# A change to a kernel

A Trainium2 kernel in raw Bass. Each change is traced through the code before it is run; then its result is given, and at the end why.

## The inputs

From the reference program:

~~~python
D_MODEL = 1024
BATCH = 1
SEQ = 512
DEPTH = 1
DEC_BATCH = 8
DEC_SEQ = 1
PAST_LEN = 4096
PAGE_SIZE = 128
MLSTM_HEADS = 4
MLSTM_WIDTH = D_MODEL
MLSTM_HEAD_DIM = MLSTM_WIDTH // MLSTM_HEADS
CHUNK = 128
S5_WIDTH = D_MODEL // 2
S5_GROUP = 16
S5_GROUPS = S5_WIDTH // S5_GROUP
S5_STATE = 64
D_FF = -(-(8 * D_MODEL) // (3 * 256)) * 256
P_TOTAL = 4 * MLSTM_WIDTH + 2 * MLSTM_HEADS + S5_WIDTH + 2 * D_MODEL
EPS = 1e-6
kernel_name = "mlstm_s5_gated_hybrid_step"
~~~

The reference program's inputs, by name, type and shape:

~~~text
x_prompt: float32 [1, 512, 1024]
x_sample: float32 [8, 1, 1024]
state_mlstm_C: float32 [1, 8, 4, 256, 256]
state_mlstm_n: float32 [1, 8, 4, 256]
state_mlstm_m: float32 [1, 8, 4]
state_s5_re: float32 [1, 8, 32, 64]
state_s5_im: float32 [1, 8, 32, 64]
norm_mix_g: float32 [1, 1024]
w_in: float32 [1, 1024, 6664]
b_in: float32 [1, 6664]
mlstm_norm_g: float32 [1, 1024]
w_a: float32 [1, 1024, 1024]
s5_A_re: float32 [1, 32, 64]
s5_A_im: float32 [1, 32, 64]
s5_log_dt: float32 [1, 32]
s5_B_re: float32 [1, 32, 64, 16]
s5_B_im: float32 [1, 32, 64, 16]
s5_C_re: float32 [1, 32, 16, 64]
s5_C_im: float32 [1, 32, 16, 64]
s5_D: float32 [1, 512]
w_glu: float32 [1, 512, 512]
b_glu: float32 [1, 512]
w_b: float32 [1, 512, 1024]
w_out: float32 [1, 1024, 1024]
norm_ffn_g: float32 [1, 1024]
w_ff1: float32 [1, 1024, 2816]
w_ff3: float32 [1, 1024, 2816]
w_ff2: float32 [1, 2816, 1024]
norm_final_g: float32 [1024]
~~~

## The kernel

This version passes the check below. Parts that the changes do not touch are left out, as marked.

~~~python
from contextlib import ExitStack
import concourse.bass as bass
from concourse import mybir
F32 = mybir.dt.float32
F32R = mybir.dt.float32r
ALU = mybir.AluOpType
ACT = mybir.ActivationFunctionType
P = 128
D = 1024
KC = D // P
SEQ, NS = 512, 8
T = SEQ + NS
HALVES = ((0, 256), (256, 264))
H, DH = 4, 256
NE = DH // P
SC = SEQ // P
# ... lines 17 to 21 left out
NCOL = 1 + NB + NS
# ... lines 23 to 39 left out
for _name, _n in (("bias", 7), ("skip", 1), ("norm_g", 2), ("acol", SC), ("samp", 24),
# ... lines 41 to 87 left out
        self.eng, self.sem, self.n, self.base, self.coef, self.i = eng, sem, 0, 0, 0, None
# ... lines 89 to 93 left out
    def add(self, ins):
        ins.then_inc(self.sem, 1)
        self.n += 1
# ... lines 97 to 101 left out
def build(nc, wst, xt, small, apar, vbias, c0, y_o, cp_o, mp_o, s5p_o, cs_o, ns_o, ms_o, s5s_o):
    v_scr = nc.dram_tensor("v_scratch", (NS, DH), F32, kind="Internal").ap()
# ... lines 104 to 106 left out
    with ctx:
        def sem(name):
            return ctx.enter_context(nc.semaphore(name))
# ... lines 110 to 123 left out
        ones = sb("ones", [P, P])
# ... lines 125 to 150 left out
        S = sb("s5_state", [P, 2, PAIRS, NCOL])
# ... lines 152 to 154 left out
        pt = [sb(f"pool_tmp{k}", [P, 4 * P]) for k in range(2)]
# ... lines 156 to 158 left out
        Wt = sb("attn_weights", [P, SC, SEQ])
        KS = sb("k_scaled", [P, SC, DH])
        V = sb("V", [P, SC, DH + 1], pad=256)
        assert cursor[0] - at_wt >= 4 * KC * T
        at_kt = cursor[0]
        kT = sb("kT", [P, NE, T])
        qT = sb("qT", [P, NE, T])
        vb = sb("v_bias", [P, DH])
        at_os = cursor[0]
        oS = sb("o_gate", [P, NE, T])
        HO = sb("head_h", [P, NE, T])
        emt = sb("exp_minus_m", [P, SEQ])
        CO = sb("c_prompt_out", [P, NE, DH + 1])
        spl = sb("sample_small", [P, 5, NE * NS])
        st = sb("s5_sample_tmp", [P, 2, 2 * PAIRS * NS])
        wk4 = sb("wk_columns", [P, SC])
        m_out = sb("m_out", [H, 1 + NS])
        a_tile = sb("abar_tile", [P, 2, 3, 64 + PAIRS])
        at_cs = cursor[0]
        CS = sb("c_samples", [P, NS, NE, DH])
        at_vb = cursor[0]
        BAQ = sb("b_abar_by_step", [P, PAIRS, 2, 2, P])
        UQ = sb("u_by_step", [P, PAIRS, 2, NB + NS])
        assert cursor[0] <= nc.sbuf_usable_end, (cursor[0], nc.sbuf_usable_end)
        Wf = Wt[:].rearrange("p a b -> p (a b)")
        vB = sb("v_spread", [P, NS, DH], at=at_wt)
        den_mag = S1[:].rearrange("p a b c -> p (a b c)")
        HQ = Wf[:, 0:NE * T].rearrange("p (e t) -> p e t", e=NE)
        rs = Wf[:, NE * T:(NE + 1) * T]
        def smv(name):
# ... lines 189 to 194 stand in the diff
        s0 = smv("s0").rearrange("p (c g b) -> p c g b", c=2, b=NS)
        n0 = smv("n0").rearrange("p (h d b) -> p h d b", h=H, d=NE)
        BR, BI = smv("b_re"), smv("b_im")
        CR, CI = smv("c_re"), smv("c_im")
        X = sb("x_tokens", [P, KC, T], at=at_cs)
        gt = [sb(f"gate_tmp{k}", [H, T], at=at_wt + 4 * T * k) for k in range(5)]
        on4 = sb("gate_ones", [H, SEQ], at=at_wt + 4 * T * 5)
        xg = [sb(f"x_scaled{k}", [P, T], at=at_wt + 2112 * (2 + k)) for k in range(2)]
        rx = sb("x_rstd", [P, T], at=at_wt + 2112 * 4)
        par = sb("a_params", [P, 3, 272], at=at_os)
        tp = [sb(f"s5_setup{k}", [P, 272], at=at_os + 3328 + 1088 * k) for k in range(7)]
        tb = [sb(f"bbar_tmp{k}", [P, 512], at=at_ba + 2048 * k) for k in range(4)]
        tb2 = [sb(f"bbar_tmp_b{k}", [P, 512], at=at_vb + 2048 * k) for k in range(4)]
        sel = sb("sel_rows", [H, H, P], at=at_wt + 4 * T * 5 + 2048)
        r24 = sb("sample_gates", [H, 24], at=at_wt + 4 * T * 5 + 4096)
        av = gt[2][:, 0:SEQ]
        HAf = sb("heads_out", [P, KC - NE, T], at=at_kt + 4 * 4 * T + 4 * KC * T)
        X1 = sb("x_residual", [P, KC, T], at=at_wt)
        sg = sb("glu_out", [P, 4, T], at=at_wt)
        YH = sb("s5_high", [P, 4, T], F32R, at=at_wt + 4 * 4 * T)
        YL = sb("s5_low", [P, 4, T], F32R, at=at_vb)
        SG = sb("first_gates", [P, 4, T], at=at_kt)
        HAH = sb("heads_high", [P, KC, T], F32R, at=at_small)
        Y2H = sb("y2_high", [P, 4, T], F32R, at=at_small + 4 * KC * T)
        Y2L = sb("y2_low", [P, 4, T], F32R, at=at_small + 4 * KC * T + 4 * 4 * T)
        at_mh = at_small + 2 * 4 * KC * T
        assert at_mh + 4 * KC * T <= at_s1
# ... lines 222 to 242 left out
        Q = ctx.enter_context(nc.psum_tensor("Q", [P, 4, 512], F32))
# ... lines 244 to 249 left out
            return A if g == 1 or m >= 3 else B
        x_in = [sem(f"x_in{k}") for k in range(4)]
        gb_in, par_in, sm_in = sem("gb_in"), sem("par_in"), sem("sm_in")
        w_in = [sem(f"w_in{s}") for s in range(RING)]
        w_hi, w_lo = sem("w_hi"), sem("w_lo")
        unit_done = sem("unit_done")
        sq_ready, sq_added, sq_summed, uq_clear, packed = sem("sq_ready"), sem("sq_added"), sem("sq_summed"), sem("uq_clear"), sem("packed")
        hp_ready, baq_dve, scan_known = sem("hp_ready"), sem("baq_dve"), sem("scan_known")
        rx_root, xg_ready, hh_ready, hl_ready = sem("rx_root"), sem("xg_ready"), sem("hh_ready"), sem("hl_ready")
        consts, rows_in, fexp, fln, gates_ready = sem("consts"), sem("rows_in"), sem("fexp"), sem("fln"), sem("gates_ready")
        r24_raw, r24_ready, cols_done, cols_used = sem("r24_raw"), sem("r24_ready"), sem("cols_done"), sem("cols_used")
        s5_dt, s5_arg, s5_mag, s5_ang, s5_trig = sem("s5_dt"), sem("s5_arg"), sem("s5_mag"), sem("s5_ang"), sem("s5_trig")
        s5_den, s5_rden, s5_params = sem("s5_den"), sem("s5_rden"), sem("s5_params")
        pow_ready, f_ready, bbar_ready = sem("pow_ready"), sem("f_ready"), sem("bbar_ready")
        dve_own, act_own, pool_own = sem("dve_own"), sem("act_own"), sem("pool_own")
        u_ready, k0_ready, k1_ready, q0_ready, q1_ready = (sem(n) for n in ("u_ready", "k0_ready", "k1_ready", "q0_ready", "q1_ready"))
        built_ba, baq_act, uq_ready = sem("built_ba"), sem("baq_act"), sem("uq_ready")
        built, ca_built, ca_ready = sem("built"), sem("ca_built"), sem("ca_ready")
        conv_done, conv_used = sem("conv_done"), sem("conv_used")
        x_done = sem("x_done")
        x_used = sem("x_used")
        scanned = sem("scanned")
        mb_out, mb_first, mb_in, exp_ready, w_ready = (sem(n) for n in ("mb_out", "mb_first", "mb_in", "exp_ready", "w_ready"))
        vb_in, v_ready = sem("vb_in"), sem("v_ready")
        scores_done, s_ready = sem("scores_done"), sem("s_ready")
        o0_ready, o1_ready = sem("o0_ready"), sem("o1_ready")
        num_done, den_abs, h_ready, qn_ready = sem("num_done"), sem("den_abs"), sem("h_ready"), sem("qn_ready")
        kt_done, ks_ready, c_done, co_ready = sem("kt_done"), sem("ks_ready"), sem("c_done"), sem("co_ready")
# ... lines 278 to 284 stand in the diff
        small_out, ha_in, x1_in = sem("small_out"), sem("ha_in"), sem("x1_in")
        hah_ready, hal_ready = sem("hah_ready"), sem("hal_ready")
        yh_ready, yl_ready, glu_sig, y2h_ready, y2_raw, y2_ready = (sem(n) for n in ("yh_ready", "yl_ready", "glu_sig", "y2h_ready", "y2_raw", "y2_ready"))
        gate_ready, mix_used, mix_raw, mh_ready, ml_ready, curb = (sem(n) for n in ("gate_ready", "mix_used", "mix_raw", "mh_ready", "ml_ready", "curb"))
        x1_half, ffb_half = sem("x1_half"), sem("ffb_half")
        x1_ready, fsq_ready, fsq_added, fsq_summed, xs_ready, xfh_ready, xfl_ready = (sem(n) for n in ("x1_ready", "fsq_ready", "fsq_added", "fsq_summed", "xs_ready", "xfh_ready", "xfl_ready"))
        fr_root, fr_ready = sem("fr_root"), sem("fr_ready")
        ffa_ready, ffa_silu, ffb_ready, hid_raw, hidh_ready, hidl_ready = (sem(n) for n in ("ffa_ready", "ffa_silu", "ffb_ready", "hid_raw", "hidh_ready", "hidl_ready"))
        x2_ready, xsq2, x2_added, fin_root, y_ready, y_out = (sem(n) for n in ("x2_ready", "xsq2", "x2_added", "fin_root", "y_ready", "y_out"))
        block = ctx.enter_context(nc.Block())
        def bcast(ap, axis, shape):
            return ap.unsqueeze(axis).broadcast_to(shape)
        def step_rows(jj, q):
            return BA[32 * jj:32 * jj + 32, 3 - q:L:4, :, :].rearrange("p k c n -> p c k n")
        @block.sync
        def _(sp):
            for k in range(4):
                sp.dma_start(X[:, 2 * k:2 * k + 2, :], xt[:, 2 * k:2 * k + 2, :]).then_inc(x_in[k], 16)
            def load(n, unit=None):
                unit = n.val() if unit is None else unit
                sp.dma_start(raw[n.slot()][:], wst[bass.ds(unit, 1)].rearrange("a p n -> (a p) n")).then_inc(w_in[n.slot()], 16)
            for n in range(RING):
                load(At(n))
            with sp.Fori(1, FIRST_FILL // RING) as i:
                for s in range(RING):
                    sp.wait_ge(w_lo, RING * i + s - RING + 1)
                    load(At(s, RING, i))
# ... lines 312 to 319 left out
        def _(act):
# ... lines 321 to 406 left out
            def body(h):
# ... lines 408 to 421 left out
                def scale_cs():
                    act.wait_ge(c_in, 16 * h + 16)
                    for b in range(NS):
# ... lines 425 to 439 left out
                for j in range(SC):
                    last = act.activation(Wt[:, j, P * j:SEQ], MB[:, 0, P * j:SEQ], ACT.Exp,
                                          bias=par_of(h, "acol")[:, j:j + 1], scale=-1.0)
                last.then_inc(exp_ready, 1)
                after(n.plus(5))
                if h >= 1:
                    spread(2)
                after(n.plus(6))
                if h >= 1:
                    spread(3).then_inc(baq_act, 1)
                act.wait_ge(v_ready, h + 1)
                act.dma_start(v_scr, vS[P - NS:P, :]).then_inc(vs_out, 16)
                if h == 0:
                    scale_cs()
                else:
                    gelu(h - 1)
                    act.wait_ge(y_done, h)
                    pad_ca()
                act.wait_ge(unit_done, n.val(1, 8))
                act.activation(oS[:, 0, 0:256], G[:, B, 0:256], ACT.Sigmoid, bias=par_of(h, "bias")[:, 5:6])
                act.activation(oS[:, 0, 256:T], G[:, B + 1, 0:264], ACT.Sigmoid, bias=par_of(h, "bias")[:, 5:6]).then_inc(o0_ready, 1)
                high(n.plus(7 + RING))
                if h == 0:
                    act.wait_ge(built_ba, 1)
                    act.wait_ge(bbar_ready, 1)
                    spread(0)
                    spread(1).then_inc(baq_act, 1)
# ... lines 467 to 473 stand in the diff
                act.dma_start(vB[:].rearrange("p b e -> p (b e)"), v_scr.rearrange("b e -> (b e)").partition_broadcast(P)).then_inc(vb_spread, 16)
                act.wait_ge(kt_done, h + 1)
                act.wait_ge(s_ready, h + 1)
                for j in range(SC):
                    last = copy(KS[:, j, :], G[:, B + j // 2, 256 * (j % 2):256 * (j % 2) + 256], scale=wk4[:, j:j + 1])
                last.then_inc(ks_ready, 1)
                act.wait_ge(unit_done, n.val(1, 9))
                act.activation(oS[:, 1, 0:256], G[:, A, 0:256], ACT.Sigmoid, bias=par_of(h, "bias")[:, 6:7])
                act.activation(oS[:, 1, 256:T], G[:, A + 1, 0:264], ACT.Sigmoid, bias=par_of(h, "bias")[:, 6:7]).then_inc(o1_ready, 1)
                high(n.plus(8 + RING))
                if h == 0:
                    pad_ca()
                act.wait_ge(conv_done, h + 1)
                for jj in range(PAIRS):
                    r = slice(32 * jj, 32 * jj + 32)
                    last = copy(Kb[r, :, r], Q[r, 3, 0:256].rearrange("p (d c) -> p d c", d=L))
                last.then_inc(conv_used, 1)
                act.wait_ge(x_done, h + 1)
                for c in range(2):
                    last = copy(S[:, c, :, 1:NCOL].rearrange("p (b j) n -> p b j n", b=2),
                                G[:, B:B + 2, 0:288].rearrange("p b (j c n) -> p b j c n", j=2, c=2)[:, :, :, c, :])
                last.then_inc(x_used, 1)
                act.wait_ge(c_done, h + 1)
                if h >= 1:
                    act.wait_ge(co_out, 16 * h)
                for d in range(NE):
                    last = copy(CO[:, d, :], G[:, A + d, 0:DH + 1])
# ... lines 501 to 515 left out
                act.activation(HQ, HO[:], ACT.Square).then_inc(hq_ready, 1)
# ... lines 517 to 523 left out
                act.wait_ge(rms_done, h + 1)
                act.activation(rs[:, 0:SEQ], Q[:, 0, :], ACT.Sqrt, bias=eps[:, 0:1], scale=1.0 / DH)
                act.activation(rs[:, SEQ:T], Q[:, 2, 0:NS], ACT.Sqrt, bias=eps[:, 0:1], scale=1.0 / DH).then_inc(rms_root, 1)
# ... lines 527 to 589 left out
        def _(pool):
# ... lines 591 to 594 left out
            def add(o, a, b):
                own.do(tt(o, a, b, ALU.add))
# ... lines 597 to 653 left out
            def scan_powers():
                chain = p0[:, 0:32 * LEVELS].rearrange("p (l c x) -> p l c x", c=2, x=16)
# ... lines 656 to 679 left out
            def build_ba(i):
                for c, src in enumerate((BR, BI)):
                    own.do(pool.tensor_copy(BA[:, 0, c, :], src[:, 64 * i:64 * i + 64]))
                for lev, w in enumerate((1, 2, 4)):
# ... lines 684 to 687 left out
                    f0, f1 = (x[:, 0:P * w].rearrange("p (k n) -> p k n", n=64) for x in (p0, p1))
                    g0, g1 = (x[:, 0:P * w].rearrange("p (k c n) -> p k c n", c=2, n=64) for x in (p0, p1))
# ... lines 690 to 696 left out
            def build_ca(i):
                for c in range(2):
                    own.do(pool.tensor_copy(CAP[:, 0, c, :], CP[:, c, i, :]))
                for lev, a, o, w in ((0, 0, 1, 1), (1, 0, 2, 2), (2, 0, 4, 4), (2, 4, 8, 1)):
                    a_re, a_im = (a_tile[:, c, lev, 64:64 + PAIRS].unsqueeze(1).unsqueeze(3).broadcast_to([P, 2 * w, PAIRS, 16]) for c in range(2))
                    b = CAP[:, a:a + w].rearrange("p k c (j n) -> p (k c) j n", n=16)
                    f0, f1 = (x[:, 0:P * w].rearrange("p (k j n) -> p k j n", j=PAIRS, n=16) for x in (p0, p1))
                    g0, g1 = (x[:, 0:P * w].rearrange("p (k c n) -> p k c n", c=2, n=64) for x in (p0, p1))
# ... lines 705 to 716 left out
            def spread_uq(h):
                pool.wait_ge(u_ready, h + 1)
                ut = YS[:, h, 0:SEQ].rearrange("p (h q b) -> p h q b", h=2, q=4)
                for jj in range(PAIRS):
                    r = slice(32 * jj, 32 * jj + 32)
                    for q in range(4):
                        own.do(pool.tensor_copy(UQ[32 * q:32 * q + 32, jj, :, 0:NB], ut[r, :, q, :]))
                    last = pool.tensor_copy(UQ[96:128, jj, 1, NB:NB + NS], YS[r, h, SEQ:T])
                    if jj < PAIRS - 1:
                        own.do(last)
                last.then_inc(uq_ready, 1)
                pool.wait_ge(uq_ready, h + 1)
            guards = [0]
            def guard(s, value):
                g = guards[0] = guards[0] + 1
                pool.wait_ge(s, value)
                return tt(junk_p[:, g:g + 1], junk_p[:, 0:1], junk_p[:, 0:1], ALU.mult)
            def load_vb(h):
                pool.dma_start(vb[:], vbias[h:h + 1].rearrange("a n -> (a n)").partition_broadcast(P)).then_inc(vb_in, 16)
            def load_cs(h):
                pool.dma_start(CS[:].rearrange("p a b c -> p (a b c)"), c0[h:h + 1].rearrange("a p n -> (a p) n")).then_inc(c_in, 16)
            def mask(h):
                guard(exp_ready, h + 1)
                for j in range(SC):
                    dg = Wt[:, j, P * j:P * j + P]
                    last = pool.affine_select(out=dg, in_=dg, compare_op=ALU.is_ge, fill=0.0, base=0,
                                              pattern=[[1, P]], channel_multiplier=-1)
                last.then_inc(w_ready, 1)
# ... lines 745 to 757 stand in the diff
                    guard(v_ready, h + 1)
                    load_vb(h + 1)
                    pool.wait_ge(baq_act, h + 1)
                    pool.wait_ge(baq_dve, 1)
                    take_powers(h + 1)
                    build_ba(h + 1)
                    pool.wait_ge(built_ba, h + 2)
                    pool.wait_ge(ca_ready, h + 1)
                    build_ca(h + 1)
                    pool.wait_ge(x_done, h + 1)
                    spread_uq(h + 1)
                guard(co_ready, h + 1)
                pool.dma_start(cp_o[h:h + 1].rearrange("a p n -> (a p) n"), CO[:].rearrange("p a b -> p (a b)")).then_inc(co_out, 16)
                guard(c_new, h + 1)
                guard(smp_done, h + 1)
                pool.dma_start(cs_o[h:h + 1].rearrange("a p n -> (a p) n"), CS[:].rearrange("p a b c -> p (a b c)")).then_inc(cs_out, 16)
                if h < H - 1:
                    guard(cs_out, 16 * h + 16)
                    load_cs(h + 1)
                    guard(ha_ready, h + 1)
                    pool.dma_start(ha_scr[:, 2 * h:2 * h + 2, :], HO[:]).then_inc(ha_out, 16)
            p0, p1 = pt[0][:], pt[1][:]
            load_vb(0)
            guard(xg_ready, 2 * KC)
            load_cs(0)
            mul(t[2], ar, ar)
            mul(t[6], ai, ai)
            tt(t[2], t[2], t[6], ALU.add).then_inc(s5_den, 1)
            pack_c()
            pool.wait_ge(uq_clear, 1)
            spread_uq(0)
            form_f()
            form_bbar()
# ... lines 791 to 796 stand in the diff
            guard(qn_ready, H)
            pool.dma_start(ns_o, n0).then_inc(small_out, 16)
            pool.dma_start(mp_o, m_out[:, 0:1]).then_inc(small_out, 16)
            pool.dma_start(ms_o, m_out[:, 1:1 + NS]).then_inc(small_out, 16)
            guard(s5s_ready, H)
            pool.dma_start(s5s_o, s0).then_inc(small_out, 16)
            guard(scanned, H)
            pool.dma_start(s5p_o, s5p[:]).then_inc(small_out, 16)
            guard(ha_out, 16 * (H - 1))
            guard(cs_out, 16 * H)
            pool.dma_start(HAf[:], ha_scr).then_inc(ha_in, 16)
            guard(co_out, 16 * H).then_inc(stores_done, 1)
            pool.wait_ge(small_out, 80)
            pool.wait_ge(yl_ready, 8)
            pool.dma_start(X1[:], xt).then_inc(x1_in, 16)
        @block.vector
        def _(dve):
            own = Order(dve, dve_own)
            tt, ts, stt = dve.tensor_tensor, dve.tensor_scalar, dve.scalar_tensor_tensor
            def low(n):
                dve.wait_ge(w_hi, n.val(1, 1))
                tt(WL[n.slot()][:], raw[n.slot()][:], WH[n.slot()][:].bitcast(F32), ALU.subtract).then_inc(w_lo, 1)
            def done(n):
                dve.wait_ge(unit_done, n.val(1, 1))
            credits = [0]
            def credit(s, k=1):
                credits[0] += 1
# ... lines 824 to 848 left out
            own.add(dve.memset(ones[:], 1.0))
# ... lines 850 to 947 left out
            own.do(tt(m_out[:, 1:1 + NS], r24[:, 0:8], ig[:, SEQ:T], ALU.max))
            own.add(tt(r24[:, 8:16], ig[:, SEQ:T], m_out[:, 1:1 + NS], ALU.subtract))
            own.add(ts(r24[:, 16:24], m_out[:, 1:1 + NS], -1.0, None, ALU.mult))
            own.do(tt(r24[:, 0:8], r24[:, 0:8], m_out[:, 1:1 + NS], ALU.subtract))
# ... lines 952 to 967 left out
            own.add(dve.tensor_copy(hpv("acol").rearrange("p h j -> p j h"), G[:, B + 1, 0:SC * H].rearrange("p (j h) -> p j h", h=H)))
# ... lines 969 to 971 left out
            def body(h):
# ... lines 973 to 990 left out
                dve.wait_ge(w_ready, h + 1)
                own.do(dve.tensor_copy(wk4[:], Wt[:, :, SEQ - 1]))
                dve.wait_ge(scores_done, h + 1)
                for j in range(SC):
                    w = SEQ - P * j
                    q_bank, q_off = (j, 0) if j < 2 else (2, 256 * (j - 2))
                    last = tt(Wt[:, j, P * j:SEQ], Q[:, q_bank, q_off:q_off + w], Wt[:, j, P * j:SEQ], ALU.mult)
                    if j < SC - 1:
                        own.add(last)
                last.then_inc(s_ready, 1)
                own.add(tt(kw, kT[:, :, SEQ:T], bcast(samp[:, 8:16], 1, [P, NE, NS]), ALU.mult))
                n_i = n0[:, h, :, :]
                own.do(tt(t8, n_i, bcast(samp[:, 0:8], 1, [P, NE, NS]), ALU.mult))
                own.do(tt(n_i, t8, kw, ALU.add))
                tt(qn, n_i, qT[:, :, SEQ:T], ALU.mult).then_inc(qn_ready, 1)
                if h == 0:
                    dve.wait_ge(built_ba, 1)
                    for q in (2, 3):
                        for jj in range(PAIRS):
                            for g in range(2):
                                last = ts(BAQ[32 * q:32 * q + 32, jj, :, :, 64 * g:64 * g + 64], step_rows(jj, q),
                                          parity[32 * jj:32 * jj + 32, g:g + 1], None, ALU.mult)
                    last.then_inc(baq_dve, 1)
                done(n.plus(7))
                low(n.plus(7 + RING))
                dve.wait_ge(den_abs, h + 1)
                own.do(tt(emt[:], emt[:], den_mag, ALU.max))
# ... lines 1018 to 1023 stand in the diff
                low(n.plus(8 + RING))
                dve.wait_ge(vb_spread, 16 * h + 16)
                dve.wait_ge(c_scaled, h + 1)
                for b in range(NS):
                    for d in range(NE):
                        last = stt(CS[:, b, d, :], vB[:, b, :], kw[:, d, b:b + 1], CS[:, b, d, :], ALU.mult, ALU.add)
                        if b < NS - 1 or d < NE - 1:
                            own.add(last)
                last.then_inc(c_new, 1)
                dve.wait_ge(x_used, h + 1)
                if h == 0:
                    dve.wait_ge(scan_known, 1)
                g4 = slice(PAIRS * h, PAIRS * h + PAIRS)
                s_i = s0[:, :, g4, :]
                u1, u2 = (st[:, x, :].rearrange("p (c j b) -> p c j b", c=2, b=NS) for x in range(2))
                own.add(tt(u1, s_i, par_of(h, "one_re").unsqueeze(1).unsqueeze(3).broadcast_to([P, 2, PAIRS, NS]), ALU.mult))
                im2 = par_of(h, "one_im").rearrange("p (c j) -> p c j", c=2)
                for c in range(2):
                    own.add(tt(u2[:, c], s0[:, 1 - c, g4, :], bcast(im2[:, c], 2, [P, PAIRS, NS]), ALU.mult))
                own.settle()
                own.do(tt(u1, u1, u2, ALU.add))
                own.do(tt(S[:, :, :, 1 + NB:NCOL], S[:, :, :, 1 + NB:NCOL], u1, ALU.add))
                dve.tensor_copy(s_i, S[:, :, :, 1 + NB:NCOL]).then_inc(s5s_ready, 1)
                def doubling(lev):
                    sh = 1 << lev
                    m = NB - sh
                    re = par_of(h, "scan_re")[:, PAIRS * lev:PAIRS * lev + PAIRS].unsqueeze(1).unsqueeze(3).broadcast_to([P, 2, PAIRS, m])
                    im = par_of(h, "scan_im")[:, 2 * PAIRS * lev:2 * PAIRS * (lev + 1)].rearrange("p (c j) -> p c j", c=2).unsqueeze(3).broadcast_to([P, 2, PAIRS, m])
                    src, dst = S[:, :, :, 1:1 + m], S[:, :, :, 1 + sh:1 + NB]
                    a, b = S1[:, :, :, 0:m], S2[:, :, :, 0:m]
                    own.add(tt(a, src, re, ALU.mult))
                    own.do(tt(b, S[:, ::-1, :, 1:1 + m], im, ALU.mult))
                    own.do(tt(a, a, b, ALU.add))
                    own.do(tt(dst, dst, a, ALU.add))
                more = h < H - 1
                def filled(unit):
                    done(At(unit))
                    low(At(unit + RING))
# ... lines 1062 to 1067 stand in the diff
                doubling(1)
                if more:
                    k_or_q(h + 1, 0)
                else:
                    filled(gate_at(0, 0))
                doubling(2)
                if more:
                    k_or_q(h + 1, 1)
                else:
                    doubling(3)
                    filled(gate_at(1, 0))
                    doubling(4)
                dve.wait_ge(t_done, h + 1)
                own.add(dve.tensor_copy(de[:, 0, :], Q[:, 0, 16:24]))
                own.add(stt(YS[:, h, SEQ:T], YS[:, h, SEQ:T], par_of(h, "skip"), Q[:, 0, 24:32], ALU.mult, ALU.add))
                own.settle()
                own.do(stt(rc[:, 0, :], de[:, 0, :], -1.0, de[:, 0, :], ALU.mult, ALU.max))
                own.do(tt(rc[:, 0, :], rc[:, 0, :], samp[:, 16:24], ALU.max))
                own.do(dve.reciprocal(rc[:, 0, :], rc[:, 0, :]))
                tt(HO[:, :, SEQ:T], Q[:, 0, 0:16].rearrange("p (e b) -> p e b", e=NE), bcast(rc[:, 0, :], 1, [P, NE, NS]),
# ... lines 1088 to 1097 stand in the diff
                own.do(dve.reciprocal(rs, rs))
                for e in range(NE):
                    own.add(stt(HO[:, e, :], HO[:, e, :], par_of(h, "norm_g")[:, e:e + 1], rs, ALU.mult, ALU.mult))
                own.settle()
                dve.wait_ge(o1_ready, h + 1)
                tt(HO[:], HO[:], oS[:], ALU.mult).then_inc(ha_ready, 1)
                if more:
                    k_or_q(h + 1, 3)
                    end_scan()
            dve.wait_ge(s5_params, 1)
            for h in range(H):
                body(h)
            for m in range(4):
                dve.wait_ge(yh_ready, m + 1)
                tt(YL[:, m, :], YS[:, m, :], YH[:, m, :].bitcast(F32), ALU.subtract).then_inc(yl_ready, 1)
            done(At(gate_at(1, 1)))
            low(At(gate_at(1, 1) + RING))
            dve.wait_ge(hah_ready, KC)
            for e in range(NE):
                tt(HAL[:, KC - NE + e, :], HO[:, e, :], HAH[:, KC - NE + e, :].bitcast(F32), ALU.subtract).then_inc(hal_ready, 1)
            done(At(gate_at(0, 2)))
            low(At(gate_at(0, 2) + RING))
            dve.wait_ge(hal_ready, NE)
            dve.wait_ge(stores_done, 1)
            for k in range(KC - NE):
                tt(HAL[:, k, :], HAf[:, k, :], HAH[:, k, :].bitcast(F32), ALU.subtract).then_inc(hal_ready, 1)
            for m in range(4):
# ... lines 1125 to 1159 left out
            for m, n in steps(dve, KC, 1, 3, N_OUT):
                done(n)
                mm = bass.ds(m.val(), 1)
                bank = 2 * ((m.static + 1) % 3)
                src = [(G if bank < 4 else Q)[:, (bank + h) % 4:(bank + h) % 4 + 1, 0:w] for h, (_, w) in enumerate(HALVES)]
                tt(X1[:, mm, 0:256], X1[:, mm, 0:256], src[0], ALU.add).then_inc(x1_half, 1)
                tt(X1[:, mm, 256:T], X1[:, mm, 256:T], src[1], ALU.add).then_inc(x1_ready, 1)
                dve.wait_ge(xfl_ready, m.val(1, 1))
                dve.tensor_copy(cur_b[:, 0:1], g_ffn[:, mm]).then_inc(curb, 1)
# ... lines 1169 to 1171 left out
                ts(xs[0][:], X1[:, mm, :].squeeze(1), cur_b[:, 0:1], None, ALU.mult).then_inc(xs_ready, 1)
# ... lines 1173 to 1177 left out
                tt(HL[:, mm, :], xs[0][:].unsqueeze(1), HH[:, mm, :].bitcast(F32), ALU.subtract).then_inc(xfl_ready, 1)
# ... lines 1179 to 1203 left out
            for m, n in steps(dve, KC, 3, 2, N_DOWN, loops=3):
# ... lines 1205 to 1209 left out
                mm = bass.ds(m.val(), 1)
                pair = A if m.static % 2 == 0 else B
                tt(X1[:, mm, 0:256], X1[:, mm, 0:256], G[:, pair:pair + 1, 0:256], ALU.add).then_inc(x1_half, 1)
                tt(X1[:, mm, 256:T], X1[:, mm, 256:T], G[:, pair + 1:pair + 2, 0:264], ALU.add).then_inc(x2_ready, 1)
# ... lines 1214 to 1222 left out
        def _(pe):
            mm = pe.matmul
# ... lines 1225 to 1227 left out
            def product(slot, hi, lo, out, cols, start=True, stop=True, ready=None, past=0, w0=0):
                n = len(cols)
                for x, k in enumerate(cols):
# ... lines 1231 to 1233 left out
                    for t, (w, h) in enumerate(((WH, hi), (WH, lo), (WL, hi))):
                        for o, (c0_, width) in zip(out, HALVES):
                            last = mm(o, w[slot][:, c], h[:, k, c0_:c0_ + width],
# ... lines 1237 to 1242 left out
            for p in range(4):
                pe.wait_ge(sq_added, p + 1)
                for half, (c0_, w) in enumerate(HALVES):
                    last = mm(Q[:, 2 + half, 0:w], ones[:], x_sq[:, 2 * p, c0_:c0_ + w], start=p == 0, stop=p == 3)
                    if p == 3:
                        last.then_inc(sq_summed, 1)
            for half, (c0_, w) in enumerate(HALVES):
                c = slice(c0_, c0_ + w)
                for k in range(KC):
# ... lines 1252 to 1255 left out
                    for t, (wt, h) in enumerate(((WH, HH), (WH, HL), (WL, HH))):
                        last = mm(G[0:64, A + half, 0:w], wt[0][:, wc], h[:, k, c], start=k == 0 and t == 0, stop=k == KC - 1 and t == 2)
                    for u, out in ((1, G[:, B + half, 0:w]),) + (((2, Q[:, half, 0:w]),) if half == 0 else ()):
                        if half == 0 and k == 0:
                            pe.wait_ge(w_hi, u + 1)
                        for t, h in enumerate((HH, HL)):
                            mm(out, WH[u][:, P * k:P * k + P], h[:, k, c], start=k == 0 and t == 0, stop=False)
# ... lines 1263 to 1265 left out
                for k in range(KC):
                    last = mm(G[:, B + half, 0:w], WL[1][:, P * k:P * k + P], HH[:, k, c], start=False, stop=k == KC - 1)
                if half == 1:
                    last.then_inc(unit_done, 1)
                    for k in range(KC):
                        for t, h in enumerate((HH, HL)):
                            mm(Q[:, 1, 0:w], WH[2][:, P * k:P * k + P], h[:, k, c], start=k == 0 and t == 0, stop=False)
                pe.wait_ge(w_lo, 3)
                for k in range(KC):
                    last = mm(Q[:, half, 0:w], WL[2][:, P * k:P * k + P], HH[:, k, c], start=False, stop=k == KC - 1)
# ... lines 1276 to 1281 left out
            def gate_columns():
                pe.wait_ge(r24_raw, 1)
                for j in range(SC):
                    pe.transpose(G[:, B + 1, H * j:H * j + H], av[:, P * j:P * j + P], ident[0:H, 0:H])
                pe.wait_ge(r24_ready, 1)
                for h in range(H):
                    last = mm(G[:, B + 1, 64 + 24 * h:64 + 24 * h + 24], sel[:, h, :], r24[:], start=True, stop=True)
# ... lines 1289 to 1299 left out
            def v_tile(n, tile):
                cols = slice(P * tile, P * tile + P) if tile < 4 else slice(T - P, T)
                out = G[:, A + tile // 2, 256 * (tile % 2):256 * (tile % 2) + 256] if tile < 4 else G[:, B, 0:256]
                for k in range(KC):
                    sl = n.plus(5 + k // 4).slot()
                    wc = slice(256 * (k % 4), 256 * (k % 4) + 256)
                    for t, (w, h) in enumerate(((WH, HH), (WH, HL), (WL, HH))):
                        last = mm(out, h[:, k, cols], w[sl][:, wc], start=k == 0 and t == 0, stop=k == KC - 1 and t == 2)
                return last
            def y_conv(h):
                pe.wait_ge(scanned, h + 1)
                for d in range(L):
                    mm(Q[:, 3, NB * d:SEQ], Kb[:, d, :], YS[:, h, 0:NB * (L - d)], start=d == 0, stop=False, skip_group_check=True)
                for t in range(L):
                    for c in range(2):
                        for jj in range(PAIRS):
                            last = mm(Q[32 * jj:32 * jj + 32, 3, NB * t:NB * t + NB], CA[:, t + 1, c, 32 * jj:32 * jj + 32],
                                      S[:, c, jj, 0:NB], start=False, stop=t == L - 1 and c == 1, skip_group_check=True)
                last.then_inc(y_done, 1)
            def body(h):
                n = At(N_MIX + PER_HEAD * h)
                pe.wait_ge(w_lo, n.val(1, 7))
                if h == 0:
                    pe.wait_ge(rows_in, 1)
                else:
                    pe.wait_ge(q0_ready, h + 1)
                for tile in range(5):
                    if tile == 3 and h >= 1:
                        y_conv(h - 1)
                    if tile == 4:
                        pe.wait_ge(q0_ready if h == 0 else q1_ready, h + 1)
                    last = v_tile(n, tile)
                last.then_inc(unit_done, 2)
                pe.wait_ge(k1_ready, h + 1)
                if h == 0:
                    gate_columns()
                    pe.wait_ge(q1_ready, 1)
                else:
                    pe.wait_ge(rms_root, h)
                for j in range(SC):
                    q_bank, q_off = (j, 0) if j < 2 else (2, 256 * (j - 2))
                    for e in range(NE):
                        last = mm(Q[:, q_bank, q_off:q_off + SEQ - P * j], kT[:, e, P * j:P * j + P], qT[:, e, P * j:SEQ],
                                  start=e == 0, stop=e == NE - 1)
                last.then_inc(scores_done, 1)
                pe.wait_ge(v_ready, h + 1)
                if h == 0:
# ... lines 1347 to 1354 stand in the diff
                                  start=j == 0, stop=j == SC - 1)
                last.then_inc(num_done, 1)
                pe.wait_ge(o0_ready, h + 1)
                for j in range(SC):
                    for e in range(NE):
# ... lines 1360 to 1365 stand in the diff
                    pe.wait_ge(ca_ready, h + 1)
                    if h >= 1:
                        pe.wait_ge(y_raw, h)
                    for jj in range(PAIRS):
                        for c in range(2):
                            last = mm(Q[32 * jj:32 * jj + 32, 3, 0:256], BPs[:, c, 32 * jj:32 * jj + 32],
                                      CA[:, 0:L, c, 32 * jj:32 * jj + 32], start=c == 0, stop=c == 1)
                    last.then_inc(conv_done, 1)
                    pe.wait_ge(ks_ready, h + 1)
                    pe.wait_ge(uq_ready, h + 1)
                    pe.wait_ge(baq_act, h + 1)
                    pe.wait_ge(baq_dve, 1)
                    for jj in range(PAIRS):
                        for c in range(2):
                            bank, at = B + jj // 2, 144 * (jj % 2) + 72 * c
                            mm(G[:, bank, at:at + NB + NS], BAQ[:, jj, c, 0, :], UQ[:, jj, 1, :], start=True, stop=False)
                            last = mm(G[:, bank, at:at + NB], BAQ[:, jj, c, 1, :], UQ[:, jj, 0, 0:NB], start=False, stop=True)
                    last.then_inc(x_done, 1)
                def c_prompt():
                    pe.wait_ge(ks_ready, h + 1)
                    pe.wait_ge(o1_ready, h + 1)
                    for d in range(NE):
                        for j in range(SC):
                            last = mm(G[:, A + d, 0:DH + 1], KS[:, j, P * d:P * d + P], V[:, j, :], start=j == 0, stop=j == SC - 1)
                    last.then_inc(c_done, 1)
                if h == 0:
                    c_prompt()
# ... lines 1393 to 1403 left out
                for g in range(2):
                    for j in range(4):
                        for d in range(NE):
                            last = mm(Q[32 * j:32 * j + 32, 2, 256 * g:256 * g + 256], qT[:, d, T - 32:T], CS[:, 4 * g + j, d, :],
                                      start=d == 0, stop=d == NE - 1)
                last.then_inc(smp_done, 1)
                if more:
                    pe.wait_ge(u_ready, h + 2)
                else:
                    pe.wait_ge(gate_ready, 1)
                unit(n.plus(11), HH, HL, B)
                pe.wait_ge(r_ready, h + 1)
                pe.wait_ge(qn_ready, h + 1)
                pe.wait_ge(s5s_ready, h + 1)
                for g in range(2):
                    for e in range(NE):
                        mm(Q[:, 0, 8 * e + 4 * g:8 * e + 4 * g + 4], emt[:, 256 * g + P * e:256 * g + P * e + P],
                           ident[:, 24 + 4 * g:24 + 4 * g + 100:33], start=True, stop=True)
                for e in range(NE):
                    mm(Q[:, 0, 16:24], ones[:], spl[:, 2, NS * e:NS * e + NS], start=e == 0, stop=e == NE - 1)
                for jj in range(PAIRS):
                    for c in range(2):
                        last = mm(Q[32 * jj:32 * jj + 32, 0, 24:32], CA[:, 0, c, 32 * jj:32 * jj + 32], S[:, c, jj, 1 + NB:NCOL],
                                  start=c == 0, stop=c == 1)
                last.then_inc(t_done, 1)
                if more:
                    pe.wait_ge(k0_ready, h + 2)
# ... lines 1431 to 1442 stand in the diff
                else:
                    pe.wait_ge(gate_ready, 2)
                    unit(n.plus(12), HH, HL, A)
                    pe.wait_ge(gate_ready, 3)
                    unit(n.plus(13), HH, HL, B)
            for h in range(H):
                body(h)
            for m in range(4):
                glu(m)
            pe.wait_ge(y2_raw, 3)
            unit(At(gate_at(1, 2)), HH, HL, gate_pair(1, 2))
            for m in range(KC):
                if m >= 3:
                    if m == 3:
                        pe.wait_ge(mix_used, 5)
                    else:
                        pe.wait_ge(gate_ready, 2 * m)
                    unit(At(gate_at(0, m)), HH, HL, B)
                if m == 0:
                    pe.wait_ge(y2_raw, 4)
                    pe.wait_ge(yl_ready, 8)
                else:
                    pe.wait_ge(mix_used, 2 * m if m >= 3 else 2 * m - 1)
                unit(At(mix_at(0, m)), Y2H, Y2L, mix_pair(0, m), cols=range(4))
                if m >= 3:
                    pe.wait_ge(gate_ready, 2 * m + 1)
                    unit(At(gate_at(1, m)), HH, HL, B)
# ... lines 1470 to 1485 left out
            for f, n in steps(pe, F_TILES, 2, 3, N_FF, peel=1):
                if f.i is None and f.static == 0:
# ... lines 1488 to 1490 left out
                    mm(Q[:, 2, 0:256], ones[:], facc[:, 0:256], start=True, stop=True)
                    mm(Q[:, 3, 0:264], ones[:], facc[:, 256:T], start=True, stop=True).then_inc(fsq_summed, 1)
# ... lines 1493 to 1507 left out
            mm(Q[:, 2, 0:256], ones[:], facc[:, 0:256], start=True, stop=True)
            mm(Q[:, 3, 0:264], ones[:], facc[:, 256:T], start=True, stop=True).then_inc(fsq_summed, 1)
def kernel(**inputs):
# ... lines 1511 to 1554 left out
    x = np.concatenate([a["x_prompt"].reshape(SEQ, D), a["x_sample"].reshape(NS, D)], axis=0)
# ... lines 1556 to 1583 left out
    put("s0", s0.reshape(2, NS, 16, 2, 64).transpose(3, 4, 0, 2, 1).reshape(P, 256))
    put("n0", a["state_mlstm_n"][0].reshape(NS, H, NE, P).transpose(3, 1, 2, 0).reshape(P, 64))
# ... lines 1586 to 1604 left out
    c0 = np.ascontiguousarray(a["state_mlstm_C"][0].reshape(NS, H, NE, P, DH).transpose(1, 3, 0, 2, 4).reshape(H, P, NS * NE * DH))
    arrays = {"wst": wst, "xt": xt, "small": small, "apar": apar, "vbias": vbias, "c0": c0}
    outs = {"y": (P, KC, T), "cp": (H, P, NE * (DH + 1)), "mp": (H, 1), "s5p": (P, 2, 16),
            "cs": (H, P, NS * NE * DH), "ns": (P, H, NE, NS), "ms": (H, NS), "s5s": (P, 2, 16, NS)}
# ... lines 1609 to 1617 left out
    ss = r["s5s"].reshape(2, 64, 2, 16, NS).transpose(2, 4, 3, 0, 1).reshape(2, 1, NS, 32, 64)
    cs = r["cs"].reshape(H, P, NS, NE, DH).transpose(2, 0, 3, 1, 4).reshape(1, NS, H, DH, DH)
    ns = r["ns"].transpose(3, 1, 2, 0).reshape(1, NS, H, DH)
    c = np.ascontiguousarray
    return (c(y[:SEQ]).reshape(1, SEQ, D), c(y[SEQ:]).reshape(NS, 1, D),
            c(cp[:, :, :DH])[None, None], c(cp[:, :, DH])[None, None], c(r["mp"].reshape(1, 1, H)),
            c(sp[0]), c(sp[1]), c(cs), c(ns), c(r["ms"].T)[None], c(ss[0]), c(ss[1]))
~~~

## The check

Each version is built for the chip and then run in the instruction-level simulator with its race detector on. The run must end, and the outputs must be finite and agree with the reference within bounds. A version can fail by a data race, a semaphore race, a deadlock, NaN or inf, wrong values, a read of memory that it has not written, or a refusal by the build. The simulator fills memory that was never written with NaN and refuses most reads of bytes that still belong to an earlier tile.

## Change 1, to the kernel above

~~~diff
--- before.py
+++ after.py
@@ -189,6 +189,7 @@
             return sm[:, SM[name][0]:SM[name][1]]
         def par_of(h, name):
             return hp[:, h, HP[name][0]:HP[name][1]]
+        w_sum = pt[0][:, 0:SEQ]
         def hpv(name):
             return hp[:, :, HP[name][0]:HP[name][1]]
         ident = smv("ident")
@@ -278,7 +279,8 @@
         y_done, y_raw, ys_ready = sem("y_done"), sem("y_raw"), sem("ys_ready")
         c_in, vs_out, vb_spread, c_scaled, c_new = sem("c_in"), sem("vs_out"), sem("vb_spread"), sem("c_scaled"), sem("c_new")
         smp_done, r_ready, t_done, hs_ready, s5s_ready = sem("smp_done"), sem("r_ready"), sem("t_done"), sem("hs_ready"), sem("s5s_ready")
-        hq_ready, rms_done = sem("hq_ready"), sem("rms_done")
+        hq_ready, hq_summed, rms_done = sem("hq_ready"), sem("hq_summed"), sem("rms_done")
+        w_summed, den_done = sem("w_summed"), sem("den_done")
         rms_root, ha_ready = sem("rms_root"), sem("ha_ready")
         cs_out, co_out, ha_out = sem("cs_out"), sem("co_out"), sem("ha_out")
         stores_done = sem("stores_done")
@@ -467,7 +469,7 @@
                 else:
                     scale_cs()
                 act.wait_ge(vs_out, 16 * h + 16)
-                act.wait_ge(num_done, h + 1)
+                act.wait_ge(den_done, h + 1)
                 if h >= 1:
                     act.wait_ge(scanned, h)
                 act.activation(den_mag, Q[:, 0, :], ACT.Abs).then_inc(den_abs, 1)
@@ -745,13 +747,21 @@
                 pool.wait_ge(w_ready, h + 1)
                 if h < H - 1:
                     pool.dma_start(MB[:].rearrange("p c t -> p (c t)"), mb_scr[h + 1].rearrange("c t -> (c t)").partition_broadcast(P)).then_inc(mb_in, 16)
+            def sum_weights(h):
+                pool.wait_ge(s_ready, h + 1)
+                own.add(pool.tensor_copy(p0[:, 0:P], Wt[:, 0, 0:P]))
+                add(p0[:, P:SEQ], Wt[:, 0, P:SEQ], Wt[:, 1, P:SEQ])
+                add(p0[:, 2 * P:SEQ], p0[:, 2 * P:SEQ], Wt[:, 2, 2 * P:SEQ])
+                tt(p0[:, 3 * P:SEQ], p0[:, 3 * P:SEQ], Wt[:, 3, 3 * P:SEQ], ALU.add).then_inc(w_summed, 1)
             def body(h):
                 if h == 0:
                     pool.wait_ge(bbar_ready, 1)
                 else:
                     mask(h)
+                    sum_weights(h)
                     pool.wait_ge(conv_done, h)
                 build_bp(h)
+                pool.wait_ge(den_done, h + 1)
                 if h == 0:
                     scan_powers()
                 if h < H - 1:
@@ -791,6 +801,7 @@
             take_powers(0)
             build_ba(0)
             pool.wait_ge(built_ba, 1)
+            sum_weights(0)
             build_ca(0)
             for h in range(H):
                 body(h)
@@ -1018,6 +1029,7 @@
                 own.do(dve.reciprocal(emt[:], emt[:]))
                 if h >= 1:
                     dve.wait_ge(ha_out, 16 * h)
+                dve.wait_ge(num_done, h + 1)
                 own.add(tt(HO[:, 0, 0:SEQ], Q[:, 1, :], emt[:], ALU.mult))
                 tt(HO[:, 1, 0:SEQ], Q[:, 2, :], emt[:], ALU.mult).then_inc(h_ready, 1)
                 done(n.plus(8))
@@ -1062,6 +1074,9 @@
                 def end_scan():
                     doubling(5)
                     dve.tensor_copy(s5p[:, :, g4], S[:, :, :, NB]).then_inc(scanned, 1)
+                def sum_squares():
+                    dve.wait_ge(hq_ready, h + 1)
+                    tt(HQ[:, 0, :], HQ[:, 0, :], HQ[:, 1, :], ALU.add).then_inc(hq_summed, 1)
                 doubling(0)
                 if more:
                     take_u(h + 1)
@@ -1088,10 +1103,12 @@
                    ALU.mult).then_inc(hs_ready, 1)
                 if more:
                     doubling(3)
+                    sum_squares()
                     k_or_q(h + 1, 2)
                     doubling(4)
                 else:
                     end_scan()
+                    sum_squares()
                     filled(gate_at(0, 1))
                     take_y(h)
                 dve.wait_ge(rms_root, h + 1)
@@ -1347,8 +1364,6 @@
                     pe.wait_ge(gates_ready, 1)
                 unit(n.plus(7), HH, HL, B)
                 pe.wait_ge(s_ready, h + 1)
-                for j in range(SC):
-                    mm(Q[:, 0, P * j:SEQ], ones[:], Wt[:, j, P * j:SEQ], start=j == 0, stop=j == SC - 1)
                 for e in range(NE):
                     for j in range(SC):
                         last = mm(Q[:, 1 + e, P * j:SEQ], V[:, j, P * e:P * e + P], Wt[:, j, P * j:SEQ],
@@ -1360,6 +1375,8 @@
                         last = pe.transpose(G[:, B + j // 2, 256 * (j % 2) + P * e:256 * (j % 2) + P * e + P],
                                             kT[:, e, P * j:P * j + P], ident)
                 last.then_inc(kt_done, 1)
+                pe.wait_ge(w_summed, h + 1)
+                mm(Q[:, 0, :], ones[:], w_sum, start=True, stop=True).then_inc(den_done, 1)
                 unit(n.plus(8), HH, HL, A)
                 def kernels_and_steps():
                     pe.wait_ge(built, h + 1)
@@ -1431,12 +1448,9 @@
                     unit(n.plus(12), HH, HL, A)
                 else:
                     y_conv(h)
-                pe.wait_ge(hq_ready, h + 1)
-                for e in range(NE):
-                    mm(Q[:, 0, :], ones[:], HQ[:, e, 0:SEQ], start=e == 0, stop=e == NE - 1)
-                for e in range(NE):
-                    last = mm(Q[:, 2, 0:NS], ones[:], HQ[:, e, SEQ:T], start=e == 0, stop=e == NE - 1)
-                last.then_inc(rms_done, 1)
+                pe.wait_ge(hq_summed, h + 1)
+                mm(Q[:, 0, :], ones[:], HQ[:, 0, 0:SEQ], start=True, stop=True)
+                mm(Q[:, 2, 0:NS], ones[:], HQ[:, 0, SEQ:T], start=True, stop=True).then_inc(rms_done, 1)
                 if more:
                     pe.wait_ge(k1_ready, h + 2)
                     unit(n.plus(13), HH, HL, B)
~~~

### Trace

1. Diff hunks, in order.
 - New name `w_sum = pt[0][:, 0:SEQ]`: fp32 view, 128 x 512, of `pool_tmp0`.
 - New semaphores `hq_summed`, `w_summed`, `den_done`.
 - ACT: the wait before `den_mag` from `Q[:, 0, :]` moves from `num_done` to `den_done`.
 - Pool: new `sum_weights(h)`, which writes `p0` from `Wt`. `body(h)` calls it for h >= 1, and waits `den_done` after `build_bp(h)`.
 - Pool prologue: `sum_weights(0)` between the `built_ba` wait and `build_ca(0)`.
 - DVE: `num_done` wait before the `HO` products.
 - DVE: `sum_squares()` adds `HQ[:,1]` into `HQ[:,0]`, placed after `doubling(3)` or `end_scan()`.
 - PE: four ones-matmuls into Q bank 0 are removed. One matmul from `w_sum` follows the kT transposes. The rms matmuls shrink from four to two.

2. `w_sum` operand. `pt` is `[P, 4 * P]`, so 512 columns hold `SEQ`. The matmul is fp32 ones against fp32 `w_sum`, with 512 output columns, exactly one 2 KiB bank. Pool touches only SBUF. The operands are legal.

3. Does `sum_weights` compute the same sum? j=0 contributes columns 0..511, j=1 128..511, j=2 256..511, j=3 384..511. The copy fills 0:128. The first add fills 128:512 with rows 0+1, the next adds row 2 on 256:512, the last adds row 3 on 384:512. Every column of `p0` is written, and each causal block is counted once. The ones-matmul then sums over partitions. The value is right if `p0` survives until the read.

4. Order inside `sum_weights`. The middle adds go through `own.do`. The last carries `w_summed`. Columns 0:128 come from the `own.add` copy, counted in the same `own` semaphore that the later `own.do` steps use. The body of `Order.do` is left out. Its use throughout is increment then wait on the total, which covers the copy.

5. Q bank 0. Scores j=0 were written there, and DVE reads them before `s_ready`. Pool waits `s_ready` before `w_summed`, and PE waits `w_summed` before the den matmul, so DVE's reads are over. ACT reads after `den_done`. The PSUM side is ordered.

6. ACT lost its `num_done` wait. What else did that wait cover? `vB` sits at `at_wt`, so the spread DMA overwrites `Wt`, which the num matmuls read. PE issues the num matmuls before the den matmul, and the Trainium skill's TensorE page says matmuls start and complete in program order. So `den_done` implies the num reads have finished. Pool's reads of `Wt` precede `w_summed`, which precedes `den_done`. DVE's reads of `Q[:, 1]` and `Q[:, 2]` have gained their own `num_done` wait.

7. Deadlock at h=0? PE reaches the `w_summed` wait after `o0_ready`, which ACT increments before its `den_done` wait. Pool at `sum_weights(0)` needs `s_ready` 1, which DVE gives after `w_ready` and `scores_done`. The call of `mask(0)` is not printed; it is taken to precede this point. ACT's `built_ba` and `bbar_ready` waits come after `o0_ready`, and Pool has already passed `build_ba(0)`. `build_ca(0)` feeds `ca_ready`, needed only in `kernels_and_steps`, after den. No printed cycle.

8. Who else writes `p0` while PE may be reading it? In the prologue:
 `sum_weights(0)`
 `build_ca(0)`
 `for h in range(H): body(h)`.
 `build_ca` forms `f0, f1 = (x[:, 0:P * w]... for x in (p0, p1))` and `g0, g1` likewise: scratch for its complex products. Trip lev 0 has w=1 and covers `p0` columns 0..127. Trip w=2 covers 0..255, and trip w=4 covers 0..511, all of `w_sum`. The last trip, w=1, covers 0..127 again. The products themselves are in left-out lines, but these views have no purpose other than as scratch outputs there.

9. Is some wait between the two? `den_done` is a new semaphore. The diff shows Pool waiting for it only in `body(h)`, after `build_bp(h)`. For h=0 that is after all of `build_ca(0)`. The diff adds nothing inside `build_ca`. `own` orders Pool with Pool only. The only edge to PE is `w_summed`, which runs Pool to PE and says when the sum is ready, not when the read has finished.

10. Timing by hand for h=0. Pool increments `w_summed` to 1, then issues two `tensor_copy` into `CAP`, then writes `p0[:, 0:128]`. PE after `s_ready` must still do 8 num groups (2 e by 4 j), wait `o0_ready`, do 8 transposes, and only then issue the den matmul. Pool may well overwrite `p0` before or during the read. On any schedule the accesses are unordered: PE reads 512 columns, Pool writes them. Could an older wait inside `build_ca` imply the read? That would need an increment from PE after den, such as `conv_done`; but `conv_done` 1 waits `ca_ready` 1, which depends on `build_ca(0)`, so it cannot stand there. An ACT or DVE increment after `den_abs` is not excluded by printed lines, but the old kernel had no reason for one.

11. Heads 1..3. `build_ca(h)` and `build_ba(h)` run in `body(h-1)`, before `sum_weights(h)`. After it comes `build_bp(h)`, whose body is left out, then `wait_ge(den_done, h + 1)`, then `take_powers` and the builds. Those later writers are ordered. Only head 0 has a builder using `p0` between sum and wait.

12. `sum_squares`. DVE waits `hq_ready`, adds `HQ[:,1]` into `HQ[:,0]` over all T=520 columns, and increments `hq_summed`. PE waits for that and reads both halves. `rs` starts at `NE * T`, outside HQ. ACT's square needs `hs_ready`, which DVE gives before `sum_squares()`. Whether unseen ACT lines before the square need `k_or_q(h + 1, 2)` is not shown. On the last head `scanned` precedes the `hq_ready` wait, so `y_conv(3)` can run.

13. Weighing. The reductions are algebraically sound, and the bank and `Wt` hazards are ordered. The first fault met is in head 0: `build_ca(0)` reuses `pool_tmp0` while PE's read of `w_sum` is outstanding, with no wait on `den_done` between them. Wrong denominators would follow, but the race detector should report the unordered SBUF accesses first. The forecast is a data race.

Verdict before the run: it fails with a data race (chance of passing: 6 in 100).

### Result

The version failed with a data race.

~~~text
RaceCondition: Single-core race (core 0)
WRITE(pool_tmp0_84) without proper synchronization with prior op READ(pool_tmp0_84) which is PE instruction #497, but this WRITE is only synchronized with PE instructions through #432.
Prior Instruction I-4113 :  PE Matmult wait:S[w_summed]>=1 out=[dt.float32@Q_set:[[2048, 128], [1, 512]]] in=[dt.float32@pool_tmp0_84_set:[[512, 128], [1, 512]], dt.float32@ones_58_set:[[128, 128], [1, 128]]] start_tensor_calc=True stop_tensor_calc=True tile_size=(128, 128) tile_position=(0, 0)  update:S[den_done]++1
Current Instruction I-1497 :  PL TensorTensor wait:S[pool_own]>=68 out=[dt.float32@pool_tmp0_84_set:[[512, 128], [1, 128]]] in=[dt.float32@c_abar_packed_79_set:[[1152, 128], [1, 128]], dt.float32@abar_tile_102_set+64:[[408, 128], [0, 2], [1, 4], [0, 16]]] op=AluOpType.mult  update:S[pool_own]++1
~~~

## Trying a fix

Step 8 found it, with steps 9 and 10. I-4113 is PE's `w_sum` read; I-1497 is `build_ca(0)`'s first product, writing 128 `pool_tmp0` columns from `CAP`. A `den_done` wait ending `sum_weights` orders both call sites and also precedes unprinted `build_bp`, a possible user.

~~~diff
--- before.py
+++ after.py
@@ -754,4 +754,5 @@
                 add(p0[:, 2 * P:SEQ], p0[:, 2 * P:SEQ], Wt[:, 2, 2 * P:SEQ])
                 tt(p0[:, 3 * P:SEQ], p0[:, 3 * P:SEQ], Wt[:, 3, 3 * P:SEQ], ALU.add).then_inc(w_summed, 1)
+                pool.wait_ge(den_done, h + 1)
             def body(h):
                 if h == 0:
@@ -762,5 +763,4 @@
                     pool.wait_ge(conv_done, h)
                 build_bp(h)
-                pool.wait_ge(den_done, h + 1)
                 if h == 0:
                     scan_powers()
~~~

Every Pool write after `sum_weights` now follows the matmul that reads `w_sum`. PE needs `built` and `ca_ready` only in `kernels_and_steps`, after `den_done`, so the printed waits close no cycle. The count stays h + 1 per head. What remains is a left-out line wanting `build_ca(0)` or `build_bp` earlier, or a fault in `sum_squares` that this race hid; passing is likelier than not. Chance of passing: 79 in 100.

The patched version passed the check.

The pass confirms that head 0's overwrite was the fault and that the moved wait closes no cycle; it was not run on a chip. The patch cures the fault and keeps the whole change. It gives up Pool's overlap of `build_ca(0)`, and of `build_bp` in each head, with the wait for PE's read. The latter order rests on a guess at the left-out `build_bp`. Tying I-1497 to the first product also rests on left-out lines.

## Why change 1 failed

Before one engine overwrites a buffer that another engine reads, a wait must imply that the read has finished. That rule comes from the message and from the Trainium skill, which says that the engines run in parallel and synchronize only through semaphores. `w_summed` carries only the other direction. In the original kernel PE summed `Wt` directly, so it did not read this scratch for the denominators. A chip could take overwritten columns into the denominators too (not run).

The trace in hindsight. The forecast was right, and steps 8 to 10 decided it. Step 10 is false in "8 num groups (2 e by 4 j)": these are 8 matmuls in 2 accumulation groups. Step 8 took the product outputs from left-out lines, and step 10 left an unseen wait inside `build_ca` open; the message settles both for the write that it names. Step 7 assumed an unprinted `mask(0)` call. It is also false in saying that `ca_ready` is "needed only in `kernels_and_steps`": Pool waits for it in `body(h)` before `build_ca(h + 1)`, though after the `den_done` wait, so the forecast does not change. Step 11's "Only head 0" rests on the left-out `build_bp`. The patched version waits before `build_bp`, so its pass does not settle that step. Step 12's doubt about unseen ACT lines is met by the pass, in the simulator.

To carry over. When a result handed to another engine is placed in shared scratch, list each later writer of that scratch, on the producing engine or another, helper calls in the prologue included, and check that each follows a wait that implies the consumer's completion, directly or through other waits.
